# A change to a kernel

A Trainium2 kernel in Tile. Each change is traced through the code before it is run; then its result is given, and at the end why.

## The inputs

From the reference program:

~~~python
D_MODEL = 1024
BATCH = 1
SEQ = 256
DEPTH = 2
HEAD_DIM = 64
ATTN_BLOCK = 128
DIL_PATTERNS = ((128, 1), (512, 4), (2048, 16))
N_DIL = 3
DIL_HEADS = 6
CONV_WIDTH = 384
CONV_K = 3
NSA_Q_HEADS = 6
NSA_KV_HEADS = 2
NSA_GROUP = NSA_Q_HEADS // NSA_KV_HEADS
CMP_BLOCK = 32
CMP_STRIDE = 16
CMP_HIDDEN = 128
SEL_BLOCK = 64
N_SEL = 16
NSA_WINDOW = 512
N_NSA_BRANCH = 3
SWA_Q_HEADS = 6
SWA_KV_HEADS = 2
SWA_GROUP = SWA_Q_HEADS // SWA_KV_HEADS
SWA_WINDOW = 128
BRANCH_WIDTH = 384
N_BRANCH = 4
D_FF = 2816
N_EXPERTS = 8
TOP_K = 2
D_FF_EXPERT = 3584
PLE_DIM = 256
LN_EPS = 1e-5
ALPHA = (2 * DEPTH) ** 0.25
BETA = (8 * DEPTH) ** -0.25
NEG_INF = -1e30
DIL_WIDTH = N_DIL * DIL_HEADS * HEAD_DIM
NSA_KV_WIDTH = NSA_KV_HEADS * HEAD_DIM
SWA_KV_WIDTH = SWA_KV_HEADS * HEAD_DIM
N_IN = sum(COLUMN_SIZES)
kernel_name = 'hybrid_dilated_conv_nsa_swa_moe_deepnorm'
~~~

The reference program's inputs, by name, type and shape:

~~~text
x: float32 [1, 256, 1024]
p: float32 [2, 1, 256, 256]
w_in: float32 [2, 1024, 6418]
conv_w: float32 [2, 3, 384]
cmp_pos: float32 [2, 2, 32, 64]
cmp_w1: float32 [2, 2, 2048, 128]
cmp_b1: float32 [2, 2, 128]
cmp_w2: float32 [2, 2, 128, 64]
cmp_b2: float32 [2, 2, 64]
sinks: float32 [2, 6]
w_branch: float32 [2, 4, 384, 1024]
w_merge_gate: float32 [2, 4, 1024, 1024]
b_merge_gate: float32 [2, 4, 1024]
w_out: float32 [2, 1024, 1024]
ln_mix_g: float32 [2, 1024]
ln_mix_b: float32 [2, 1024]
ffn_w_gate: float32 [1, 1024, 2816]
ffn_w_up: float32 [1, 1024, 2816]
ffn_w_down: float32 [1, 2816, 1024]
w_router: float32 [1, 1024, 8]
b_router: float32 [1, 8]
moe_w_gate: float32 [1, 8, 1024, 3584]
moe_w_up: float32 [1, 8, 1024, 3584]
moe_w_down: float32 [1, 8, 3584, 1024]
ple_w: float32 [2, 256, 1024]
ple_gate_w: float32 [2, 1024, 1024]
ple_gate_b: float32 [2, 1024]
ln_ffn_g: float32 [2, 1024]
ln_ffn_b: float32 [2, 1024]
~~~

## The kernel

This version passes the check below. Parts that the changes do not touch are left out, as marked.

~~~python
from contextlib import ExitStack
import concourse.bass as bass
import concourse.tile as tile
from concourse import mybir
from concourse.masks import make_identity
F32 = mybir.dt.float32
F32R = mybir.dt.float32r
BF16 = mybir.dt.bfloat16
I32 = mybir.dt.int32
AF = mybir.ActivationFunctionType
ALU = mybir.AluOpType
AX = mybir.AxisListType
PSUM = bass.MemoryType.PSUM
P = 128
S = 256
NT = S // P
D = 1024
KD = D // P
DEPTH = 2
NF = 2816 // P
NE = 8
FE = 3584
NFB = FE // 512
NVC = 260
NV = 6 * NVC
WCOL = 4 * NVC
ALPHA = (2 * DEPTH) ** 0.25
EPS = 1e-5
BIG = 1e30
GELU_C = 0.7978845608028654
PP_CONV, PP_POS, PP_B1, PP_B2K, PP_BM, PP_N = 0, 9, 41, 43, 44, 76
RW_GM, RW_BM, RW_GF, RW_BF, RW_PB, RW_V2, RW_SK, RW_N = 0, 1024, 2048, 3072, 4096, 5120, 5184, 5190
def build(ctx, tc, d):
    nc = tc.nc
    v, sc, te, gp = nc.vector, nc.scalar, nc.tensor, nc.gpsimd
    sb = ctx.enter_context(tc.tile_pool(name="sb", bufs=1))
    NRAW, NWS = 7, 3
    def stile(shape, dt, tag, bufs=1, pool=sb):
        return pool.tile(shape, dt, tag=tag, name=tag, bufs=bufs)
    ident = stile([P, P], F32, "ident")
    make_identity(nc, ident)
    ones_bf = stile([P, P], BF16, "ones_bf")
    v.memset(ones_bf, 1.0)
    mhalf = stile([P, 2], F32, "mhalf")
    v.memset(mhalf, -0.5)
    def load(src, cols):
        raw = stile([P, WCOL], F32, "raw", NRAW)
        nc.sync.dma_start(raw[:, :cols], src)
        return raw
    def split_into(hi, lo, src):
        sc.copy(hi, src)
        v.tensor_tensor(lo, src, hi.bitcast(F32), ALU.subtract)
    def wsplit(src, cols):
        raw = load(src, cols)
        hi = stile([P, WCOL], F32R, "wh", NWS)
        lo = stile([P, WCOL], F32R, "wl", NWS)
        split_into(hi[:, :cols], lo[:, :cols], raw[:, :cols])
        return hi, lo
    def mm3(ps, a, b, asl, bsl, first, last):
        (ah, al), (bh, bl) = a, b
        te.matmul(ps, ah[asl], bh[bsl], start=first, stop=False)
        te.matmul(ps, ah[asl], bl[bsl], start=False, stop=False)
        te.matmul(ps, al[asl], bh[bsl], start=False, stop=last)
    def cs(c0, n):
        return (slice(None), slice(c0, c0 + n))
    def rows_tile(i, off, n, tag="row", bufs=2):
        t = stile([P, n], F32, tag, bufs)
        nc.sync.dma_start(t, d["rows"][i:i + 1, off:off + n].broadcast_to([P, n]))
        return t
    xt_h = stile([P, KD, S], F32R, "xth")
    xt_l = stile([P, KD, S], F32R, "xtl")
    x_tok = []
    def layer_norm(y, g, b, out):
        st = stile([P, 2, 6], F32, "lnst", 2)
        for c in range(2):
            v.bn_stats(st[:, c, :], y[:, c * 512:(c + 1) * 512])
        mv = stile([P, 2], F32, "lnmv", 2)
        v.bn_aggr(mv, st)
        r = stile([P, 2], F32, "lnr", 2)
        v.tensor_scalar(r[:, 0:1], mv[:, 1:2], EPS, None, ALU.add)
        gp.tensor_tensor(r[:, 1:2], r[:, 0:1], mhalf[:, 0:1], ALU.pow)
        v.tensor_scalar(out, y, mv[:, 0:1], r[:, 1:2], ALU.subtract, ALU.mult)
        v.tensor_tensor(out, out, g, ALU.mult)
        v.tensor_tensor(out, out, b, ALU.add)
    def to_xt(ps_pool, x, t, h, l):
        for q in range(2):
            ps = ps_pool.tile([P, 512], F32, tag="mm", name="mm", bufs=3)
            for c in range(4):
                k = 4 * q + c
                te.transpose(ps[:, c * P:(c + 1) * P], x[:, k * P:(k + 1) * P], ident)
            psv = ps.rearrange("p (c n) -> p c n", c=4)
            split_into(h[:, 4 * q:4 * q + 4, t * P:(t + 1) * P],
                       l[:, 4 * q:4 * q + 4, t * P:(t + 1) * P], psv)
    with tc.tile_pool(name="mixc", bufs=1) as cp, \
         tc.tile_pool(name="psa", bufs=1, space=PSUM) as pa:
        def mm_ps():
            return pa.tile([P, 512], F32, tag="mm", name="mm", bufs=3)
        def po_ps():
            return pa.tile([P, 512], F32, tag="po", name="po", bufs=1)
        def sc_ps():
            return pa.tile([P, 1024], F32, tag="sc", name="sc", bufs=2)
        for q in range(2):
            xr = stile([P, 4, S], F32, "x", 4)
            nc.sync.dma_start(xr, d["xt"][:, 4 * q:4 * q + 4, :])
            split_into(xt_h[:, 4 * q:4 * q + 4, :], xt_l[:, 4 * q:4 * q + 4, :], xr)
        for t in range(NT):
            xx = stile([P, D], F32, "x", 4)
            nc.sync.dma_start(xx, d["x"][t])
            x_tok.append(xx)
        ma0 = stile([P, 3, P], F32, "ma0", 1, cp)
        ma1 = stile([P, 3, S], F32, "ma1", 1, cp)
        mc1 = stile([P, S], F32, "mc1", 1, cp)
        md1 = stile([P, S], F32, "md1", 1, cp)
        mcmp = stile([P, 2, 16], F32, "mcmp", 1, cp)
        vis = stile([P, 1], F32, "vis", 1, cp)
        ii = stile([P, S], I32, "ii", 1, cp)
        ff = stile([P, S], F32, "ff", 1, cp)
        def keep(ap, n, base, step, cm, fill=BIG):
            gp.affine_select(ap, ap, pattern=[[step, n]], compare_op=ALU.is_ge, fill=fill, base=base,
                             channel_multiplier=cm)
        for m in (ma0, ma1, mc1, md1, mcmp):
            v.memset(m, 0.0)
        for g, mod in ((1, 4), (2, 16)):
            gp.iota(ii, pattern=[[-1, S]], base=S, channel_multiplier=1)
            v.tensor_scalar(ii, ii, mod - 1, None, ALU.bitwise_and)
            v.tensor_copy(ff, ii)
            v.tensor_scalar(ff, ff, 0.0, BIG, ALU.not_equal, ALU.mult)
            v.tensor_copy(ma0[:, g, :], ff[:, :P])
            v.tensor_copy(ma1[:, g, :], ff)
        for g in range(3):
            keep(ma0[:, g, :], P, 0, -1, 1)
            keep(ma1[:, g, :], S, P, -1, 1)
        keep(ma1[:, 0, :], S, 0, 1, -1)
        keep(mc1, S, P, -1, 1)
        keep(md1, S, P, -1, 1)
        keep(md1, S, -1, 1, -1)
        for t in range(NT):
            keep(mcmp[:, t, :], 16, t * P - 31, -16, 1)
        v.memset(vis, 1.0)
        keep(vis, 1, -31, 0, 1, fill=0.0)
        for i in range(DEPTH):
            with tc.tile_pool(name=f"mix{i}", bufs=1) as mp:
                pp = stile([P, PP_N], F32, "pp", 1, mp)
                nc.sync.dma_start(pp, d["pp"][i])
                bmh = stile([P, 32], F32, "bmh", 1, mp)
                v.tensor_scalar(bmh, pp[:, PP_BM:PP_BM + 32], 0.5, None, ALU.mult)
                small = rows_tile(i, RW_V2, RW_N - RW_V2, "small", 1)
                b2v = small[:, :64]
                nsk = stile([P, 6], F32, "nsk", 1, mp)
# ... lines 150 to 153 left out
                def zmm():
                    f = zidx[0]
                    zidx[0] += 1
                    w = wsplit(d["wz"][i, f], 1024)
                    ps = mm_ps()
                    for k in range(KD):
                        mm3(ps[:, :S], w, (xt_h, xt_l), cs(k * P, P), (slice(None), k), k == 0, k == KD - 1)
                    return ps
                def ztile(scale=None, tag="za", bufs=16, off=0, width=S):
                    ps = zmm()
                    z = stile([P, width], F32, tag, bufs, mp)
                    if scale is None:
                        v.tensor_copy(z[:, off:off + S], ps[:, :S])
                    else:
                        sc.mul(z[:, off:off + S], ps[:, :S], scale)
                    return z
                NSC = -0.125
                za = {}
                def z_a(j):
                    for g in range(3):
                        za["q", g, j] = ztile(NSC)
                        za["k", g, j] = ztile()
                vt = stile([P, NT, NV], F32, "vt", 1, mp)
                def z_v():
                    for c in range(6):
                        pst = [mm_ps() for _ in range(NT)]
                        for half in range(2):
                            w = wsplit(d["wv"][i, 2 * c + half], WCOL)
                            for kk in range(4):
                                k = 4 * half + kk
                                for t in range(NT):
                                    mm3(pst[t][:, :NVC], (xt_h, xt_l), w, (slice(None), k, slice(t * P, t * P + P)),
                                        cs(kk * NVC, NVC), k == 0, k == KD - 1)
                        for t in range(NT):
                            (sc.copy if t else v.tensor_copy)(vt[:, t, c * NVC:(c + 1) * NVC], pst[t][:, :NVC])
                def branch_out(ps, hi, lo, scale):
                    sc.mul(hi, ps, scale)
                    v.scalar_tensor_tensor(lo, ps, scale, hi.bitcast(F32), ALU.mult, ALU.subtract)
                def new_branch():
                    return [(stile([P, S], F32R, "brh", 9, mp), stile([P, S], F32R, "brl", 9, mp)) for _ in range(3)]
                def soft_tile():
                    return stile([P, 3 * S], F32, "ms", 2, mp)
                def pt_tile():
                    return stile([P, 3 * S], F32, "pt", 2, mp)
                def sm(n):
                    return stile([P, n], F32, f"sm{n}", 6, mp)
# ... lines 200 to 267 left out
                        f = stile([P, 2, 272], F32, "pt", 2, mp)
# ... lines 269 to 273 left out
                        g = stile([P, 16, 2, 16], F32, "ms", 2, mp)
# ... lines 275 to 317 left out
                def nsa_gates():
                    w = load(d["wgn"][i], KD * 18)
                    hi = stile([P, WCOL], F32R, "wh", NWS)
                    lo = stile([P, WCOL], F32R, "wl", NWS)
                    split_into(hi[:, :KD * 18], lo[:, :KD * 18], w[:, :KD * 18])
                    ps = mm_ps()
                    for k in range(KD):
                        mm3(ps[:18, :S], (hi, lo), (xt_h, xt_l), cs(k * 18, 18), (slice(None), k), k == 0, k == KD - 1)
                    gz = stile([18, S], F32, "gz", 1, mp)
                    sc.activation(gz, ps[:18, :S], AF.Tanh, scale=0.5)
                    ps = mm_ps()
                    gt = stile([P, NT, 3, 6], F32, "gtok", 1, mp)
                    for t in range(NT):
                        te.transpose(ps[:, t * 18:t * 18 + 18], gz[:, t * P:(t + 1) * P], ident[:18, :18])
                    v.tensor_scalar(gt.rearrange("p t b h -> p (t b h)"), ps[:, :36], 1.0, None, ALU.add)
                    v.tensor_scalar(gt[:, 0, 0, :], gt[:, 0, 0, :], vis, None, ALU.mult)
                    return gt
                def attn_c(br, zq, zs, zw, vc, gt):
                    for j in range(3):
                        for t in range(NT):
# ... lines 338 to 376 left out
                def conv(br):
                    for j in range(3):
                        gb, gc, hb = (ztile() for _ in range(3))
                        u = stile([P, S + 2], F32, "cu", 2, mp)
                        v.memset(u[:, 0:2], 0.0)
                        v.tensor_tensor(u[:, 2:], gc, hb, ALU.mult)
                        y = stile([P, S], F32, "cy", 2, mp)
                        cw = pp[:, PP_CONV + 3 * j:PP_CONV + 3 * j + 3]
                        v.tensor_scalar(y, u[:, 0:S], cw[:, 0:1], None, ALU.mult)
                        v.scalar_tensor_tensor(y, u[:, 1:S + 1], cw[:, 1:2], y, ALU.mult, ALU.add)
                        v.scalar_tensor_tensor(y, u[:, 2:S + 2], cw[:, 2:3], y, ALU.mult, ALU.add)
                        v.tensor_tensor(y, y, gb, ALU.mult)
                        branch_out(y, br[j][0], br[j][1], 0.5)
                merged = stile([P, KD, S], F32, "merged", 1, mp)
                m_split = [None] * KD
                def gates(m):
                    gs = []
                    for j in range(KD):
                        w = wsplit(d["wmg"][i, m, j], 1024)
                        ps = mm_ps()
                        for k in range(KD):
                            mm3(ps[:, :S], w, (xt_h, xt_l), cs(k * P, P), (slice(None), k), k == 0, k == KD - 1)
                        g = stile([P, S], F32, "gt", 10, mp)
                        sc.activation(g, ps[:, :S], AF.Tanh, bias=bmh[:, m * 8 + j:m * 8 + j + 1], scale=0.5)
                        gs.append(g)
                    return gs
                def merge(m, br, gs, first, last):
                    for jp in range(4):
                        w = wsplit(d["wbr"][i, m, jp], 768)
                        for j2 in range(2):
                            j = 2 * jp + j2
                            ps = mm_ps()
                            for k in range(3):
                                mm3(ps[:, :S], w, br[k], cs((j2 * 3 + k) * P, P), cs(0, S), k == 0, k == 2)
                            dst = merged[:, j, :] if first else gs[j]
                            v.scalar_tensor_tensor(dst, gs[j], 1.0, ps[:, :S], ALU.add, ALU.mult)
                            if not first:
                                gp.tensor_tensor(merged[:, j, :], merged[:, j, :], gs[j], ALU.add)
                            if last:
                                hi = stile([P, S], F32R, "za", 16, mp)
                                lo = stile([P, S], F32R, "za", 16, mp)
                                split_into(hi, lo, merged[:, j, :])
                                m_split[j] = (hi, lo)
# ... lines 420 to 429 left out
                sc.activation(zs[:, 0:16], psk[:, 0:16], AF.Identity, bias=pp[:, PP_B2K:PP_B2K + 1], scale=0.5)
                attn_a(2, br_a)
                zw = ztile(None, "zc", 8)
                zqc = [ztile(NSC, "zc", 8) for _ in range(3)]
                gt = nsa_gates()
                zk = ztile(None, "zc", 8)
                zqd = [ztile(NSC, "zc", 8) for _ in range(3)]
                gs = gates(0)
                merge(0, br_a, gs, True, False)
                br_c = new_branch()
                attn_c(br_c, zqc, zs, zw, vc, gt)
                br_d = new_branch()
                attn_d(br_d, zqd, zk)
                br_b = new_branch()
                conv(br_b)
                gs = gates(1)
                merge(1, br_b, gs, False, False)
                gs = gates(2)
                merge(2, br_c, gs, False, False)
                gs = gates(3)
                merge(3, br_d, gs, False, True)
                def tok_proj(pss, n, wsrc, act, tag=None):
                    for k in range(n):
                        w = wsplit(wsrc(k), 1024)
                        for t in range(NT):
                            for c in range(2):
                                a, sl = act(k, t)
                                mm3(pss[t][:, c * 512:(c + 1) * 512], a, w, sl, cs(c * 512, 512), k == 0, k == n - 1)
                pso = [sc_ps() for _ in range(NT)]
                tok_proj(pso, KD, lambda k: d["wo"][i, k], lambda k, t: (m_split[k], cs(t * P, P)))
                praw = stile([P, 2, S], F32, "praw", 1, mp)
                nc.sync.dma_start(praw, d["pt"][i])
                ph = stile([P, 2, S], F32R, "ph", 1, mp)
                pl = stile([P, 2, S], F32R, "pl", 1, mp)
                sc.mul(ph, praw, 0.5)
                v.scalar_tensor_tensor(pl, praw, 0.5, ph.bitcast(F32), ALU.mult, ALU.subtract)
                wp = [wsplit(d["wple"][i, k], 1024) for k in range(2)]
                pw = []
                for t in range(NT):
                    pw.append([])
                    for c in range(2):
                        ps = mm_ps()
                        for k in range(2):
                            mm3(ps, (ph, pl), wp[k], (slice(None), k, slice(t * P, t * P + P)), cs(c * 512, 512),
                                k == 0, k == 1)
                        o = stile([P, 512], F32, "ms" if c else "pt", 2, mp)
                        sc.copy(o, ps)
                        pw[t].append(o)
                g1 = rows_tile(i, RW_GM, D)
                b1 = rows_tile(i, RW_BM, D)
                x_new = []
                for t in range(NT):
                    xn = stile([P, D], F32, "x", 4)
                    v.scalar_tensor_tensor(xn, x_tok[t], ALPHA, pso[t], ALU.mult, ALU.add)
                    layer_norm(xn, g1, b1, xn)
                    to_xt(pa, xn, t, xt_h, xt_l)
                    x_new.append(xn)
                x_tok = x_new
                if i % 2 == 1:
                    route = moe_route(tc, d, stile, mm_ps, x_tok, xt_h, xt_l, split_into, mm3, ident, ones_bf)
                psg = [sc_ps() for _ in range(NT)]
                tok_proj(psg, KD, lambda k: d["wpg"][i, k],
                         lambda k, t: ((xt_h, xt_l), (slice(None), k, slice(t * P, t * P + P))))
                pb = rows_tile(i, RW_PB, D)
                res = []
                for t in range(NT):
                    u = stile([P, D], F32, "x", 4)
                    v.tensor_tensor(u, psg[t], pb, ALU.add)
                    sc.activation(u, u, AF.Tanh, scale=0.5)
                    for c in range(2):
                        cc = cs(c * 512, 512)
                        v.scalar_tensor_tensor(u[cc], u[cc], 1.0, pw[t][c], ALU.add, ALU.mult)
                    v.scalar_tensor_tensor(u, x_tok[t], ALPHA, u, ALU.mult, ALU.add)
                    res.append(u)
                if i % 2 == 0:
                    j = i // 2
                    psd = [sc_ps() for _ in range(NT)]
                    def gate_up(f):
                        pair = []
                        for nm in ("fg", "fu"):
                            w = wsplit(d[nm][j, f], 1024)
                            ps = mm_ps()
                            for k in range(KD):
                                mm3(ps[:, :S], w, (xt_h, xt_l), cs(k * P, P), (slice(None), k), k == 0, k == KD - 1)
                            pair.append(ps)
                        hs = stile([P, S], F32, "gt", 10, mp)
                        sc.activation(hs, pair[0][:, :S], AF.Silu)
                        v.tensor_tensor(hs, hs, pair[1][:, :S], ALU.mult)
                        hi = stile([P, S], F32R, "za", 16, mp)
                        lo = stile([P, S], F32R, "za", 16, mp)
                        split_into(hi, lo, hs)
                        return hi, lo
                    def down(f, h):
                        w = wsplit(d["fd"][j, f], 1024)
                        for t in range(NT):
                            for c in range(2):
                                mm3(psd[t][:, c * 512:(c + 1) * 512], h, w, cs(t * P, P), cs(c * 512, 512), f == 0,
                                    f == NF - 1)
                    prev = None
                    for f in range(NF):
                        h = gate_up(f)
                        if prev is not None:
                            down(f - 1, prev)
                        prev = h
                    down(NF - 1, prev)
                    g2 = rows_tile(i, RW_GF, D)
                    b2 = rows_tile(i, RW_BF, D)
                    x_new = []
                    for t in range(NT):
                        xn = res[t]
                        v.tensor_tensor(xn, xn, psd[t], ALU.add)
                        layer_norm(xn, g2, b2, xn)
                        to_xt(pa, xn, t, xt_h, xt_l)
                        x_new.append(xn)
                    x_tok = x_new
    moe(tc, d, stile, res, route, split_into, wsplit, mm3, ident)
    g2 = rows_tile(DEPTH - 1, RW_GF, D)
    b2 = rows_tile(DEPTH - 1, RW_BF, D)
    for t in range(NT):
        xn = res[t]
        layer_norm(xn, g2, b2, xn)
        nc.sync.dma_start(d["out"][t * P:(t + 1) * P, :], xn)
def moe_route(tc, d, stile, mm_ps, x_tok, xt_h, xt_l, split_into, mm3, ident, ones_bf):
    nc = tc.nc
    v, sc, te, gp = nc.vector, nc.scalar, nc.tensor, nc.gpsimd
    ut = stile([P, P], BF16, "ut")
    v.memset(ut, 1.0)
    gp.affine_select(ut, ut, pattern=[[1, P]], compare_op=ALU.is_gt, fill=0.0, base=0, channel_multiplier=-1)
    slots = stile([P, P], F32, "slots")
    gp.iota(slots, pattern=[[1, P]], base=0, channel_multiplier=0, allow_small_or_imprecise_dtypes=True)
# ... lines 560 to 566 left out
    ps = mm_ps()
# ... lines 568 to 572 left out
    ps = mm_ps()
# ... lines 574 to 579 left out
    gp.iota(idx, pattern=[[0, NT], [1, NE]], base=-NE, channel_multiplier=0, allow_small_or_imprecise_dtypes=True)
# ... lines 581 to 610 left out
    ps = mm_ps()
# ... lines 612 to 621 left out
    v.tensor_reduce(cmax, ps[:, 2 * NE:3 * NE], AX.X, ALU.max)
    cmi = stile([P, 1], I32, "cmi")
    v.tensor_copy(cmi, cmax)
    return dict(comb=comb, rank=rank, cmi=cmi, x=x_tok, slots=slots, idx=idx)
def moe(tc, d, stile, acc, r, split_into, wsplit, mm3, ident):
    nc = tc.nc
    v, sc, te, gp = nc.vector, nc.scalar, nc.tensor, nc.gpsimd
    comb, rank, slots = r["comb"], r["rank"], r["slots"]
    with tc.tile_pool(name="moe", bufs=1) as mp, tc.tile_pool(name="psb", bufs=1, space=PSUM) as pb:
        xh = stile([P, NT, D], F32R, "xh", 1, mp)
        xl = stile([P, NT, D], F32R, "xl", 1, mp)
        for t in range(NT):
            split_into(xh[:, t, :], xl[:, t, :], r["x"][t])
        def ax():
            return pb.tile([P, 512], F32, tag="ax", name="ax", bufs=2)
        def onehot(dst, rk):
            v.tensor_scalar(dst, slots, rk, None, ALU.is_equal)
        def gather(pm, n):
            eh = stile([P, KD, n], F32R, "xeh", 2, mp)
            el = stile([P, KD, n], F32R, "xel", 2, mp)
            for k in range(KD):
                ps = ax()
                for c, src in enumerate((xh, xl)):
                    for t in range(NT):
                        te.matmul(ps[:, c * n:(c + 1) * n], src[:, t, k * P:(k + 1) * P], pm[:, t, :],
                                  start=(t == 0), stop=(t == NT - 1))
                sc.copy(eh[:, k, :], ps[:, 0:n])
                v.tensor_copy(el[:, k, :], ps[:, n:2 * n])
            return eh, el
        def transpose_onehot(pm, off):
            pt = stile([P, S], F32R, "pt", 3, mp)
            ps = ax()
            for t in range(NT):
                te.transpose(ps[:, t * P:(t + 1) * P], pm[:, t, off:off + P].bitcast(F32), ident)
            sc.copy(pt, ps[:, :S])
            return pt
        def gate_up(xe, off, src, f):
            pg = pb.tile([P, 512], F32, tag="gu", name="gu", bufs=4)
            pu = pb.tile([P, 512], F32, tag="gu", name="gu", bufs=4)
            for kk in range(4):
                for nm, ps in (("mg", pg), ("mu", pu)):
                    w = wsplit(src(nm, f * 4 + kk), 1024)
                    for a in range(2):
                        k = 2 * kk + a
                        mm3(ps, xe, w, (slice(None), k, slice(off, off + P)), (slice(None), slice(a * 512, a * 512 + 512)),
                            k == 0, k == KD - 1)
            h = stile([P, 512], F32, "h", 2, mp)
            sc.activation(h, pg, AF.Silu)
            v.tensor_tensor(h, h, pu, ALU.mult)
            return h
        def down(dn, h, src, f):
            ps = ax()
            for a in range(4):
                te.transpose(ps[:, a * P:(a + 1) * P], h[:, a * P:(a + 1) * P], ident)
            hh = stile([P, 512], F32R, "hh", 2, mp)
            hl = stile([P, 512], F32R, "hl", 2, mp)
            split_into(hh, hl, ps)
            for a in range(4):
                n = 4 * f + a
                w = wsplit(src("md", n), 1024)
                for c in range(2):
                    mm3(dn[:, c * 512:(c + 1) * 512], (hh, hl), w, (slice(None), slice(a * P, a * P + P)),
                        (slice(None), slice(c * 512, c * 512 + 512)), n == 0, n == 4 * NFB - 1)
        def finish(dn, pt, wcol):
            yh = stile([P, D], F32R, "yh", 1, mp)
            yl = stile([P, D], F32R, "yl", 1, mp)
            for c in range(2):
                cc = (slice(None), slice(c * 512, c * 512 + 512))
                split_into(yh[cc], yl[cc], dn[cc])
            for t in range(NT):
                for c in range(2):
                    cc = (slice(None), slice(c * 512, c * 512 + 512))
                    ps = ax()
                    te.matmul(ps, pt[:, t * P:(t + 1) * P], yh[cc], start=True, stop=False)
                    te.matmul(ps, pt[:, t * P:(t + 1) * P], yl[cc], start=False, stop=True)
                    v.scalar_tensor_tensor(acc[t][cc], ps, wcol(t), acc[t][cc], ALU.mult, ALU.add)
        def new_dn():
            return pb.tile([P, D], F32, tag="dn", name="dn", bufs=1)
        def static_src(e):
            return lambda nm, n: d[nm][e, n]
        pending = None
        for ep in range(NE // 2):
            pm = stile([P, NT, 2 * P], F32R, "pm", 2, mp)
            for s in range(2):
                for t in range(NT):
                    onehot(pm[:, t, s * P:(s + 1) * P], rank[:, t, 2 * ep + s:2 * ep + s + 1])
            xe = gather(pm, 2 * P)
            for s in range(2):
                e = 2 * ep + s
                pt = transpose_onehot(pm, s * P)
                src = static_src(e)
                dn = None
                for f in range(NFB):
                    h = gate_up(xe, s * P, src, f)
                    if pending is not None:
                        pending()
                    if f == 0:
                        dn = new_dn()
                    def pending(dn=dn, h=h, src=src, f=f, pt=pt, e=e):
                        down(dn, h, src, f)
                        if f == NFB - 1:
                            finish(dn, pt, lambda t: comb[:, t, e:e + 1])
# ... lines 724 to 727 left out
        with tc.If(most > P):
            with tc.For_i(0, NE, 1) as e:
# ... lines 730 to 739 left out
                v.tensor_reduce(wc, prod, AX.X, ALU.add)
                pm = stile([P, NT, 2 * P], F32R, "pm", 2, mp)
                for t in range(NT):
                    onehot(pm[:, t, 0:P], rk[:, t:t + 1])
                xe = gather(pm[:, :, 0:P], P)
                pt = transpose_onehot(pm, 0)
                def src(nm, n):
                    return d[nm][bass.ds(e, 1), n].rearrange("o p c -> p (o c)")
                dn = new_dn()
                for f in range(NFB):
                    h = gate_up(xe, 0, src, f)
# ... lines 751 to 753 left out
def _layout(a):
    import numpy as np
    f = {k: np.asarray(x) for k, x in a.items()}
    def kt(w, n):
        *lead, k, m = w.shape
        return w.reshape(*lead, k // P, P, m).swapaxes(-3, -2).reshape(*lead, P, k // P * m)
    def ktiles(w):
        *lead, k, m = w.shape
        w = w.reshape(*lead, k // P, P, m // P, P)
        n = len(lead)
        w = w.transpose(*range(n), n + 2, n + 1, n, n + 3)
        return w.reshape(*lead, m // P, P, k)
# ... lines 766 to 772 left out
    def span(nm, c, n):
        return np.arange(off[nm] + c, off[nm] + c + n)
    def pair(nm, j):
        return np.concatenate([span(nm, j * 64, 64), span(nm, (3 + j) * 64, 64)])
    def za(j):
        return [span(nm, (g * 6 + 2 * j) * 64, P) for g in range(3) for nm in ("qa", "ka")]
    feats = za(0) + za(1) + za(2)
# ... lines 780 to 812 left out
    for nm, src in (("mg", "moe_w_gate"), ("mu", "moe_w_up")):
# ... lines 814 to 832 left out
def kernel(**inputs):
# ... lines 834 to 839 left out
    for k, a in arrays.items():
        d[k] = nc.dram_tensor(f"in_{k}", a.shape, mybir.dt.from_np(a.dtype), kind="ExternalInput").ap()
    d["out"] = nc.dram_tensor("out_0", (S, D), F32, kind="ExternalOutput").ap()
# ... lines 843 to 847 left out
~~~

## The check

Each version is built for the chip and then run in the instruction-level simulator with its race detector on. The run must end, and the outputs must be finite and agree with the reference within bounds. A version can fail by a data race, a semaphore race, a deadlock, NaN or inf, wrong values, a read of memory that it has not written, or a refusal by the build. The simulator fills memory that was never written with NaN and refuses most reads of bytes that still belong to an earlier tile. Tile gives a tile its slot at its first write; tiles of one tag take their slots in the order in which the code first writes them, while other ready work may be reordered; a deadlock over slots is found when the kernel is built.

## Change 1, to the kernel above

~~~diff
--- before.py
+++ after.py
@@ -34,7 +34,7 @@
     nc = tc.nc
     v, sc, te, gp = nc.vector, nc.scalar, nc.tensor, nc.gpsimd
     sb = ctx.enter_context(tc.tile_pool(name="sb", bufs=1))
-    NRAW, NWS = 7, 3
+    NRAW, NWS, NGT = 5, 4, 14
     def stile(shape, dt, tag, bufs=1, pool=sb):
         return pool.tile(shape, dt, tag=tag, name=tag, bufs=bufs)
     ident = stile([P, P], F32, "ident")
@@ -63,6 +63,18 @@
         te.matmul(ps, al[asl], bh[bsl], start=False, stop=last)
     def cs(c0, n):
         return (slice(None), slice(c0, c0 + n))
+    def tok_proj(pss, n, wsrc, act, lag):
+        ws = {}
+        for k0 in range(n + lag):
+            for t in range(NT):
+                k = k0 - t * lag
+                if not 0 <= k < n:
+                    continue
+                if k not in ws:
+                    ws[k] = wsplit(wsrc(k), 1024)
+                for c in range(2):
+                    a, sl = act(k, t)
+                    mm3(pss[t][:, c * 512:(c + 1) * 512], a, ws[k], sl, cs(c * 512, 512), k == 0, k == n - 1)
     def rows_tile(i, off, n, tag="row", bufs=2):
         t = stile([P, n], F32, tag, bufs)
         nc.sync.dma_start(t, d["rows"][i:i + 1, off:off + n].broadcast_to([P, n]))
@@ -70,29 +82,29 @@
     xt_h = stile([P, KD, S], F32R, "xth")
     xt_l = stile([P, KD, S], F32R, "xtl")
     x_tok = []
-    def layer_norm(y, g, b, out):
+    def layer_norm(y, g, b, fill, done=None):
         st = stile([P, 2, 6], F32, "lnst", 2)
         for c in range(2):
+            fill(c)
             v.bn_stats(st[:, c, :], y[:, c * 512:(c + 1) * 512])
         mv = stile([P, 2], F32, "lnmv", 2)
         v.bn_aggr(mv, st)
         r = stile([P, 2], F32, "lnr", 2)
-        v.tensor_scalar(r[:, 0:1], mv[:, 1:2], EPS, None, ALU.add)
+        gp.tensor_scalar(r[:, 0:1], mv[:, 1:2], EPS, None, ALU.add)
         gp.tensor_tensor(r[:, 1:2], r[:, 0:1], mhalf[:, 0:1], ALU.pow)
-        v.tensor_scalar(out, y, mv[:, 0:1], r[:, 1:2], ALU.subtract, ALU.mult)
-        v.tensor_tensor(out, out, g, ALU.mult)
-        v.tensor_tensor(out, out, b, ALU.add)
-    def to_xt(ps_pool, x, t, h, l):
-        for q in range(2):
-            ps = ps_pool.tile([P, 512], F32, tag="mm", name="mm", bufs=3)
-            for c in range(4):
-                k = 4 * q + c
-                te.transpose(ps[:, c * P:(c + 1) * P], x[:, k * P:(k + 1) * P], ident)
-            psv = ps.rearrange("p (c n) -> p c n", c=4)
-            split_into(h[:, 4 * q:4 * q + 4, t * P:(t + 1) * P],
-                       l[:, 4 * q:4 * q + 4, t * P:(t + 1) * P], psv)
-    with tc.tile_pool(name="mixc", bufs=1) as cp, \
-         tc.tile_pool(name="psa", bufs=1, space=PSUM) as pa:
+        v.scalar_tensor_tensor(y, y, mv[:, 0:1], g, ALU.subtract, ALU.mult)
+        for c in range(2):
+            cc = cs(c * 512, 512)
+            v.scalar_tensor_tensor(y[cc], y[cc], r[:, 1:2], b[cc], ALU.mult, ALU.add)
+            if done is not None:
+                done(c)
+    def to_xt(ps, x, t, q):
+        for c in range(4):
+            k = 4 * q + c
+            te.transpose(ps[:, c * P:(c + 1) * P], x[:, k * P:(k + 1) * P], ident)
+        split_into(xt_h[:, 4 * q:4 * q + 4, t * P:(t + 1) * P], xt_l[:, 4 * q:4 * q + 4, t * P:(t + 1) * P],
+                   ps.rearrange("p (c n) -> p c n", c=4))
+    with tc.tile_pool(name="psa", bufs=1, space=PSUM) as pa:
         def mm_ps():
             return pa.tile([P, 512], F32, tag="mm", name="mm", bufs=3)
         def po_ps():
@@ -101,45 +113,43 @@
             return pa.tile([P, 1024], F32, tag="sc", name="sc", bufs=2)
         for q in range(2):
             xr = stile([P, 4, S], F32, "x", 4)
-            nc.sync.dma_start(xr, d["xt"][:, 4 * q:4 * q + 4, :])
-            split_into(xt_h[:, 4 * q:4 * q + 4, :], xt_l[:, 4 * q:4 * q + 4, :], xr)
-        for t in range(NT):
-            xx = stile([P, D], F32, "x", 4)
-            nc.sync.dma_start(xx, d["x"][t])
-            x_tok.append(xx)
-        ma0 = stile([P, 3, P], F32, "ma0", 1, cp)
-        ma1 = stile([P, 3, S], F32, "ma1", 1, cp)
-        mc1 = stile([P, S], F32, "mc1", 1, cp)
-        md1 = stile([P, S], F32, "md1", 1, cp)
-        mcmp = stile([P, 2, 16], F32, "mcmp", 1, cp)
-        vis = stile([P, 1], F32, "vis", 1, cp)
-        ii = stile([P, S], I32, "ii", 1, cp)
-        ff = stile([P, S], F32, "ff", 1, cp)
-        def keep(ap, n, base, step, cm, fill=BIG):
-            gp.affine_select(ap, ap, pattern=[[step, n]], compare_op=ALU.is_ge, fill=fill, base=base,
-                             channel_multiplier=cm)
-        for m in (ma0, ma1, mc1, md1, mcmp):
-            v.memset(m, 0.0)
-        for g, mod in ((1, 4), (2, 16)):
-            gp.iota(ii, pattern=[[-1, S]], base=S, channel_multiplier=1)
-            v.tensor_scalar(ii, ii, mod - 1, None, ALU.bitwise_and)
-            v.tensor_copy(ff, ii)
-            v.tensor_scalar(ff, ff, 0.0, BIG, ALU.not_equal, ALU.mult)
-            v.tensor_copy(ma0[:, g, :], ff[:, :P])
-            v.tensor_copy(ma1[:, g, :], ff)
-        for g in range(3):
-            keep(ma0[:, g, :], P, 0, -1, 1)
-            keep(ma1[:, g, :], S, P, -1, 1)
-        keep(ma1[:, 0, :], S, 0, 1, -1)
-        keep(mc1, S, P, -1, 1)
-        keep(md1, S, P, -1, 1)
-        keep(md1, S, -1, 1, -1)
-        for t in range(NT):
-            keep(mcmp[:, t, :], 16, t * P - 31, -16, 1)
-        v.memset(vis, 1.0)
-        keep(vis, 1, -31, 0, 1, fill=0.0)
+            for a in range(0, 4, 2):
+                k = 4 * q + a
+                nc.sync.dma_start(xr[:, a:a + 2, :], d["xt"][:, k:k + 2, :])
+                split_into(xt_h[:, k:k + 2, :], xt_l[:, k:k + 2, :], xr[:, a:a + 2, :])
         for i in range(DEPTH):
             with tc.tile_pool(name=f"mix{i}", bufs=1) as mp:
+                ma0 = stile([P, 3, P], F32, "ma0", 1, mp)
+                ma1 = stile([P, 3, S], F32, "ma1", 1, mp)
+                mc1 = stile([P, S], F32, "mc1", 1, mp)
+                md1 = stile([P, S], F32, "md1", 1, mp)
+                mcmp = stile([P, 2, 16], F32, "mcmp", 1, mp)
+                vis = stile([P, 1], F32, "vis", 1, mp)
+                ii = stile([P, S], I32, "cu", 2, mp)
+                ff = stile([P, S], F32, "cy", 2, mp)
+                def keep(ap, n, base, step, cm, fill=BIG):
+                    gp.affine_select(ap, ap, pattern=[[step, n]], compare_op=ALU.is_ge, fill=fill, base=base,
+                                     channel_multiplier=cm)
+                for m in (ma0, ma1, mc1, md1, mcmp):
+                    v.memset(m, 0.0)
+                for g, mod in ((1, 4), (2, 16)):
+                    gp.iota(ii, pattern=[[-1, S]], base=S, channel_multiplier=1)
+                    v.tensor_scalar(ii, ii, mod - 1, None, ALU.bitwise_and)
+                    v.tensor_copy(ff, ii)
+                    v.tensor_scalar(ff, ff, 0.0, BIG, ALU.not_equal, ALU.mult)
+                    v.tensor_copy(ma0[:, g, :], ff[:, :P])
+                    v.tensor_copy(ma1[:, g, :], ff)
+                for g in range(3):
+                    keep(ma0[:, g, :], P, 0, -1, 1)
+                    keep(ma1[:, g, :], S, P, -1, 1)
+                keep(ma1[:, 0, :], S, 0, 1, -1)
+                keep(mc1, S, P, -1, 1)
+                keep(md1, S, P, -1, 1)
+                keep(md1, S, -1, 1, -1)
+                for t in range(NT):
+                    keep(mcmp[:, t, :], 16, t * P - 31, -16, 1)
+                v.memset(vis, 1.0)
+                keep(vis, 1, -31, 0, 1, fill=0.0)
                 pp = stile([P, PP_N], F32, "pp", 1, mp)
                 nc.sync.dma_start(pp, d["pp"][i])
                 bmh = stile([P, 32], F32, "bmh", 1, mp)
@@ -190,7 +200,7 @@
                     sc.mul(hi, ps, scale)
                     v.scalar_tensor_tensor(lo, ps, scale, hi.bitcast(F32), ALU.mult, ALU.subtract)
                 def new_branch():
-                    return [(stile([P, S], F32R, "brh", 9, mp), stile([P, S], F32R, "brl", 9, mp)) for _ in range(3)]
+                    return [(stile([P, S], F32R, "brh", 12, mp), stile([P, S], F32R, "brl", 12, mp)) for _ in range(3)]
                 def soft_tile():
                     return stile([P, 3 * S], F32, "ms", 2, mp)
                 def pt_tile():
@@ -396,7 +406,7 @@
                         ps = mm_ps()
                         for k in range(KD):
                             mm3(ps[:, :S], w, (xt_h, xt_l), cs(k * P, P), (slice(None), k), k == 0, k == KD - 1)
-                        g = stile([P, S], F32, "gt", 10, mp)
+                        g = stile([P, S], F32, "gt", NGT, mp)
                         sc.activation(g, ps[:, :S], AF.Tanh, bias=bmh[:, m * 8 + j:m * 8 + j + 1], scale=0.5)
                         gs.append(g)
                     return gs
@@ -434,8 +444,6 @@
                 gt = nsa_gates()
                 zk = ztile(None, "zc", 8)
                 zqd = [ztile(NSC, "zc", 8) for _ in range(3)]
-                gs = gates(0)
-                merge(0, br_a, gs, True, False)
                 br_c = new_branch()
                 attn_c(br_c, zqc, zs, zw, vc, gt)
                 br_d = new_branch()
@@ -443,20 +451,22 @@
                 br_b = new_branch()
                 conv(br_b)
                 gs = gates(1)
-                merge(1, br_b, gs, False, False)
+                merge(1, br_b, gs, True, False)
+                gs = gates(0)
+                merge(0, br_a, gs, False, False)
                 gs = gates(2)
                 merge(2, br_c, gs, False, False)
                 gs = gates(3)
                 merge(3, br_d, gs, False, True)
-                def tok_proj(pss, n, wsrc, act, tag=None):
-                    for k in range(n):
-                        w = wsplit(wsrc(k), 1024)
-                        for t in range(NT):
-                            for c in range(2):
-                                a, sl = act(k, t)
-                                mm3(pss[t][:, c * 512:(c + 1) * 512], a, w, sl, cs(c * 512, 512), k == 0, k == n - 1)
+                if i == 0:
+                    for t in range(NT):
+                        xx = stile([P, D], F32, "x", 4)
+                        nc.sync.dma_start(xx, d["x"][t])
+                        x_tok.append(xx)
+                rows = [rows_tile(i, o, D) for o in (RW_GM, RW_BM)]
                 pso = [sc_ps() for _ in range(NT)]
-                tok_proj(pso, KD, lambda k: d["wo"][i, k], lambda k, t: (m_split[k], cs(t * P, P)))
+                tok_proj(pso, KD, lambda k: d["wo"][i, k], lambda k, t: (m_split[k], cs(t * P, P)), 2)
+            with tc.tile_pool(name=f"chan{i}", bufs=1) as mp:
                 praw = stile([P, 2, S], F32, "praw", 1, mp)
                 nc.sync.dma_start(praw, d["pt"][i])
                 ph = stile([P, 2, S], F32R, "ph", 1, mp)
@@ -472,25 +482,24 @@
                         for k in range(2):
                             mm3(ps, (ph, pl), wp[k], (slice(None), k, slice(t * P, t * P + P)), cs(c * 512, 512),
                                 k == 0, k == 1)
-                        o = stile([P, 512], F32, "ms" if c else "pt", 2, mp)
+                        o = stile([P, 512], F32, "hl" if c else "hh", 2, mp)
                         sc.copy(o, ps)
                         pw[t].append(o)
-                g1 = rows_tile(i, RW_GM, D)
-                b1 = rows_tile(i, RW_BM, D)
                 x_new = []
                 for t in range(NT):
                     xn = stile([P, D], F32, "x", 4)
-                    v.scalar_tensor_tensor(xn, x_tok[t], ALPHA, pso[t], ALU.mult, ALU.add)
-                    layer_norm(xn, g1, b1, xn)
-                    to_xt(pa, xn, t, xt_h, xt_l)
+                    def fill(c):
+                        cc = cs(c * 512, 512)
+                        v.scalar_tensor_tensor(xn[cc], x_tok[t][cc], ALPHA, pso[t][cc], ALU.mult, ALU.add)
+                    layer_norm(xn, *rows, fill, lambda c: to_xt(po_ps() if c else mm_ps(), xn, t, c))
                     x_new.append(xn)
                 x_tok = x_new
                 if i % 2 == 1:
                     route = moe_route(tc, d, stile, mm_ps, x_tok, xt_h, xt_l, split_into, mm3, ident, ones_bf)
+                pb = rows_tile(i, RW_PB, D)
                 psg = [sc_ps() for _ in range(NT)]
                 tok_proj(psg, KD, lambda k: d["wpg"][i, k],
-                         lambda k, t: ((xt_h, xt_l), (slice(None), k, slice(t * P, t * P + P))))
-                pb = rows_tile(i, RW_PB, D)
+                         lambda k, t: ((xt_h, xt_l), (slice(None), k, slice(t * P, t * P + P))), 0)
                 res = []
                 for t in range(NT):
                     u = stile([P, D], F32, "x", 4)
@@ -504,6 +513,7 @@
                 if i % 2 == 0:
                     j = i // 2
                     psd = [sc_ps() for _ in range(NT)]
+                    LAG = 4
                     def gate_up(f):
                         pair = []
                         for nm in ("fg", "fu"):
@@ -512,43 +522,48 @@
                             for k in range(KD):
                                 mm3(ps[:, :S], w, (xt_h, xt_l), cs(k * P, P), (slice(None), k), k == 0, k == KD - 1)
                             pair.append(ps)
-                        hs = stile([P, S], F32, "gt", 10, mp)
+                        hs = stile([P, S], F32, "hs", 2, mp)
                         sc.activation(hs, pair[0][:, :S], AF.Silu)
                         v.tensor_tensor(hs, hs, pair[1][:, :S], ALU.mult)
-                        hi = stile([P, S], F32R, "za", 16, mp)
-                        lo = stile([P, S], F32R, "za", 16, mp)
+                        hi = stile([P, S], F32R, "fh", LAG + 3, mp)
+                        lo = stile([P, S], F32R, "fl", LAG + 3, mp)
                         split_into(hi, lo, hs)
                         return hi, lo
-                    def down(f, h):
-                        w = wsplit(d["fd"][j, f], 1024)
-                        for t in range(NT):
-                            for c in range(2):
-                                mm3(psd[t][:, c * 512:(c + 1) * 512], h, w, cs(t * P, P), cs(c * 512, 512), f == 0,
-                                    f == NF - 1)
-                    prev = None
-                    for f in range(NF):
-                        h = gate_up(f)
-                        if prev is not None:
-                            down(f - 1, prev)
-                        prev = h
-                    down(NF - 1, prev)
-                    g2 = rows_tile(i, RW_GF, D)
-                    b2 = rows_tile(i, RW_BF, D)
+                    hs, wd = {}, {}
+                    def down(f, t):
+                        if not 0 <= f < NF:
+                            return
+                        if t == 0:
+                            raw = load(d["fd"][j, f], 1024)
+                            wd[f] = [stile([P, D], F32R, n, LAG + 2, mp) for n in ("dh", "dl")]
+                            split_into(*wd[f], raw[:, :D])
+                        for c in range(2):
+                            mm3(psd[t][:, c * 512:(c + 1) * 512], hs[f], wd[f], cs(t * P, P), cs(c * 512, 512),
+                                f == 0, f == NF - 1)
+                    for f in range(NF + 1 + LAG):
+                        if f < NF:
+                            hs[f] = gate_up(f)
+                        if f == NF:
+                            rows = [rows_tile(i, o, D) for o in (RW_GF, RW_BF)]
+                        down(f - 1, 0)
+                        down(f - 1 - LAG, 1)
                     x_new = []
                     for t in range(NT):
                         xn = res[t]
-                        v.tensor_tensor(xn, xn, psd[t], ALU.add)
-                        layer_norm(xn, g2, b2, xn)
-                        to_xt(pa, xn, t, xt_h, xt_l)
+                        def fill(c):
+                            cc = cs(c * 512, 512)
+                            v.tensor_tensor(xn[cc], xn[cc], psd[t][cc], ALU.add)
+                        layer_norm(xn, *rows, fill, lambda c: to_xt(po_ps() if c else mm_ps(), xn, t, c))
                         x_new.append(xn)
                     x_tok = x_new
-    moe(tc, d, stile, res, route, split_into, wsplit, mm3, ident)
-    g2 = rows_tile(DEPTH - 1, RW_GF, D)
-    b2 = rows_tile(DEPTH - 1, RW_BF, D)
-    for t in range(NT):
-        xn = res[t]
-        layer_norm(xn, g2, b2, xn)
-        nc.sync.dma_start(d["out"][t * P:(t + 1) * P, :], xn)
+                else:
+                    moe(tc, d, mp, stile, res, route, split_into, load, (NRAW, NWS), mm3, ident, (pa, mm_ps, po_ps, sc_ps),
+                        (xt_h, xt_l))
+                    rows = [rows_tile(i, o, D) for o in (RW_GF, RW_BF)]
+                    for t in range(NT):
+                        xn = res[t]
+                        layer_norm(xn, *rows, lambda c: None, lambda c: nc.sync.dma_start(
+                            d["out"][t * P:(t + 1) * P, c * 512:(c + 1) * 512], xn[:, c * 512:(c + 1) * 512]))
 def moe_route(tc, d, stile, mm_ps, x_tok, xt_h, xt_l, split_into, mm3, ident, ones_bf):
     nc = tc.nc
     v, sc, te, gp = nc.vector, nc.scalar, nc.tensor, nc.gpsimd
@@ -623,22 +638,42 @@
     cmi = stile([P, 1], I32, "cmi")
     v.tensor_copy(cmi, cmax)
     return dict(comb=comb, rank=rank, cmi=cmi, x=x_tok, slots=slots, idx=idx)
-def moe(tc, d, stile, acc, r, split_into, wsplit, mm3, ident):
+def moe(tc, d, mp, stile, acc, r, split_into, load, bufs, mm3, ident, ps_pools, xt):
     nc = tc.nc
     v, sc, te, gp = nc.vector, nc.scalar, nc.tensor, nc.gpsimd
     comb, rank, slots = r["comb"], r["rank"], r["slots"]
-    with tc.tile_pool(name="moe", bufs=1) as mp, tc.tile_pool(name="psb", bufs=1, space=PSUM) as pb:
+    pa, mm_ps, po_ps, sc_ps = ps_pools
+    NRAW, NWS = bufs
+    NMR = 12
+    count = [0]
+    def wsplit(src, cols):
+        n = count[0] % (NMR + NRAW)
+        count[0] += 1
+        if n < NMR:
+            raw = stile([P, D], F32, "mraw", NMR, mp)
+            nc.sync.dma_start(raw, src)
+        else:
+            raw = load(src, D)
+        hi = stile([P, WCOL], F32R, "wh", NWS)
+        lo = stile([P, WCOL], F32R, "wl", NWS)
+        split_into(hi[:, :D], lo[:, :D], raw[:, :D])
+        return hi, lo
+    if True:
         xh = stile([P, NT, D], F32R, "xh", 1, mp)
         xl = stile([P, NT, D], F32R, "xl", 1, mp)
         for t in range(NT):
             split_into(xh[:, t, :], xl[:, t, :], r["x"][t])
         def ax():
-            return pb.tile([P, 512], F32, tag="ax", name="ax", bufs=2)
+            return sc_ps()
         def onehot(dst, rk):
             v.tensor_scalar(dst, slots, rk, None, ALU.is_equal)
-        def gather(pm, n):
-            eh = stile([P, KD, n], F32R, "xeh", 2, mp)
-            el = stile([P, KD, n], F32R, "xel", 2, mp)
+        def gather(pm, n, odd):
+            if odd:
+                eh = stile([P, KD, n], F32R, "xth")
+                el = stile([P, KD, n], F32R, "xtl")
+            else:
+                eh = stile([P, KD, n], F32R, "xeh", 1, mp)
+                el = stile([P, KD, n], F32R, "xel", 1, mp)
             for k in range(KD):
                 ps = ax()
                 for c, src in enumerate((xh, xl)):
@@ -656,8 +691,8 @@
             sc.copy(pt, ps[:, :S])
             return pt
         def gate_up(xe, off, src, f):
-            pg = pb.tile([P, 512], F32, tag="gu", name="gu", bufs=4)
-            pu = pb.tile([P, 512], F32, tag="gu", name="gu", bufs=4)
+            pg = mm_ps()
+            pu = mm_ps()
             for kk in range(4):
                 for nm, ps in (("mg", pg), ("mu", pu)):
                     w = wsplit(src(nm, f * 4 + kk), 1024)
@@ -670,7 +705,7 @@
             v.tensor_tensor(h, h, pu, ALU.mult)
             return h
         def down(dn, h, src, f):
-            ps = ax()
+            ps = po_ps()
             for a in range(4):
                 te.transpose(ps[:, a * P:(a + 1) * P], h[:, a * P:(a + 1) * P], ident)
             hh = stile([P, 512], F32R, "hh", 2, mp)
@@ -683,20 +718,22 @@
                     mm3(dn[:, c * 512:(c + 1) * 512], (hh, hl), w, (slice(None), slice(a * P, a * P + P)),
                         (slice(None), slice(c * 512, c * 512 + 512)), n == 0, n == 4 * NFB - 1)
         def finish(dn, pt, wcol):
-            yh = stile([P, D], F32R, "yh", 1, mp)
-            yl = stile([P, D], F32R, "yl", 1, mp)
+            yh = stile([P, D], F32R, "x", 4)
+            yl = stile([P, D], F32R, "x", 4)
             for c in range(2):
                 cc = (slice(None), slice(c * 512, c * 512 + 512))
                 split_into(yh[cc], yl[cc], dn[cc])
             for t in range(NT):
                 for c in range(2):
                     cc = (slice(None), slice(c * 512, c * 512 + 512))
-                    ps = ax()
+                    if c == 0:
+                        pss = ax()
+                    ps = pss[cc]
                     te.matmul(ps, pt[:, t * P:(t + 1) * P], yh[cc], start=True, stop=False)
                     te.matmul(ps, pt[:, t * P:(t + 1) * P], yl[cc], start=False, stop=True)
                     v.scalar_tensor_tensor(acc[t][cc], ps, wcol(t), acc[t][cc], ALU.mult, ALU.add)
         def new_dn():
-            return pb.tile([P, D], F32, tag="dn", name="dn", bufs=1)
+            return sc_ps()
         def static_src(e):
             return lambda nm, n: d[nm][e, n]
         pending = None
@@ -705,7 +742,7 @@
             for s in range(2):
                 for t in range(NT):
                     onehot(pm[:, t, s * P:(s + 1) * P], rank[:, t, 2 * ep + s:2 * ep + s + 1])
-            xe = gather(pm, 2 * P)
+            xe = gather(pm, 2 * P, ep % 2 == 1)
             for s in range(2):
                 e = 2 * ep + s
                 pt = transpose_onehot(pm, s * P)
@@ -741,7 +778,7 @@
                 pm = stile([P, NT, 2 * P], F32R, "pm", 2, mp)
                 for t in range(NT):
                     onehot(pm[:, t, 0:P], rk[:, t:t + 1])
-                xe = gather(pm[:, :, 0:P], P)
+                xe = gather(pm[:, :, 0:P], P, False)
                 pt = transpose_onehot(pm, 0)
                 def src(nm, n):
                     return d[nm][bass.ds(e, 1), n].rearrange("o p c -> p (o c)")
~~~

### Trace

1. The hunks, in order.
- `NRAW, NWS, NGT = 5, 4, 14`: depths of tags "raw", "wh"/"wl" and "gt".
- `tok_proj` moves up and gains `lag`, with weights kept in `ws`.
- `layer_norm` gains `fill`/`done`, reorders its arithmetic and puts the epsilon add on `gp`. `to_xt` now does one half per call, on a PSUM tile given to it.
- `xt` loads are split in two. Masks move into each `mix{i}` pool, and `ii`/`ff` take tags "cu"/"cy".
- "brh"/"brl" go from 9 to 12. Merge order becomes 1, 0, 2, 3. The `x` load moves after the merges.
- A `chan{i}` pool holds everything after the output projection. `pw` uses tags "hh"/"hl".
- The dense FFN gets `LAG = 4` with tags "hs", "fh", "fl", "dh", "dl".
- `moe` runs inside `chan1` on the `psa` PSUM tags, with "mraw", "xth"/"xtl" for odd pairs, and "x" for `yh`/`yl`.

2. Space. "raw" plus "wh"/"wl" was 7×4160 + 6×4160 = 54080 bytes, and is now 5×4160 + 8×4160 = 54080, the same. In the mix pool the branches add 6144 and "gt" 4096, while `praw`, `ph`, `pl` (6144) and `ii`, `ff` (2048) leave. The net growth is 2048 bytes. The printed tags total about 96.5 KB in `sb` and 109 KB in mix, below the roughly 208 KiB (212992 bytes) that the Trainium skill's SBUF page gives as usable. Some tags in attention, compression and routing are left out, so an exact total cannot be formed and a little doubt remains.

3. `chan1` in bytes: `praw`/`ph`/`pl` 6144, "hh"/"hl" 8192, `xh`/`xl` 16384, "xeh"/"xel" 16384, "pm" 2×2048 = 4096, "pt" 3072, "h" 4096, "mraw" 49152. That is 107520, no larger than mix. `chan0` has "dh"/"dl" 6×4096×2 = 49152 and "fh"/"fl" 14336, so it is smaller.

4. `tok_proj` with lag 2, n = 8. At k0=0 and 1 only t=0 works, on weights 0 and 1. At k0=2, t=0 uses `ws[2]` and t=1 uses `ws[0]`. At k0=4, `ws[4]` needs the slot of `ws[0]`, whose last read was at k0=2. Three weights are live among four slots. At k0=8 and 9 t=0 is skipped and t=1 finishes 6 and 7. Each t sees `k == 0` once as start and `k == n - 1` once as stop. With lag 0 it is the old loop.

5. `layer_norm`. Is the value the same? `(y - mean) * g`, then `(y * r) + b`, equals the old (y−mean)·r·g+b. Each `fill(c)` except the final norm's `lambda c: None` writes a half before `bn_stats` reads that half. `gp.tensor_scalar` reads `mv` and writes `r` in SBUF, with no PSUM operand. Its successor, the `pow` on the same engine, reads the same partitions, hence the same core's share. The one cross-engine edge, `r` to the vector instruction, is a tile dependency.

6. Closures: `fill` and the `done` lambda name `xn`, `t`, `x_tok`, but are called inside the same trip, before `x_tok = x_new`. `gate_up` has its own local `hs`, while `down` reads the outer dictionary `hs`, assigned before the first call. Both resolve.

7. Transposes: `to_xt(po_ps() if c else mm_ps(), ...)` uses a [P,512] tile, one bank. `done(0)` covers columns 0–511, which are k=0..3; `done(1)` covers k=4..7. The half being transposed has just been finished, so no unfinished value enters `xt_h`.

8. Masks: `ii` and `ff` are each one tile, reused in both trips of g, so only one of two "cu" and "cy" slots is taken. `conv` later writes [P,258] and [P,256] there, after the masks. The max size per tag covers both. The masks are rebuilt in layer 1 before attention, so no read precedes their writes.

9. Branches and merges. `br_a`, `br_c`, `br_d`, `br_b` are all live by `gates(1)`: 4×3 = 12 pairs, 12 slots, exactly enough. `merge(1, ..., True, False)` writes all eight `merged[:, j, :]`, and `merge(0)` then adds, so `merged` is initialised first. "gt": gates(1) takes 8, gates(0) takes 6 more, and its last two wait for reads by merge(1), which precede it. No cycle. "za" at the last merge takes 16 tiles, after `conv` has released its own.

10. "x" order: two `xr`, two `xx`, two `xn`, two `u`, then layer 1's two `xn` and two `u`. `xn` in layer 1 reuses layer 0's `xn`, dead after the residual. `u` reuses layer 0's `res`, dead after `fill`. "row": GM, BM, then PB after the norms, then GF, BF; every waiter's predecessor reads come earlier in the code.

11. Dense FFN, NF=22. Trip 0 has `gate_up(0)` only. Trip 1 loads `wd[0]` and runs t=0. Trip 5 runs `down(4, 0)` and `down(0, 1)`. Five `wd` are live and six slots exist. `hs[f]` lives from trip f to f+5, six live of seven. The last trip, 26, runs `down(25, 0)`, which returns, and `down(21, 1)`, which stops the sum. Both `psd` tiles fill "sc" after `psg` is consumed; gate_up uses "mm", so no slot is wanted that only later work frees.

12. MoE PSUM: mm 3 + po 1 + sc 2×2 banks = 8. Could `dn` and `ax` deadlock on two "sc" slots? At a change of expert, `dn` is in one slot; `transpose_onehot` or gather uses the other and releases it. The pending finish drains `dn` into `yh`/`yl`, uses two `ax` tiles, and only afterwards is the next `dn` first written, in the following pending call. No `ax` falls between `new_dn` and that write. `pg`, `pu` and a third "mm" slot rotate behind the Silu and multiply; `down` transposes in "po", freed by `split_into`. No circular wait appears.

13. `finish`: `pss` is taken at c=0, and `pss[cc]` puts c=0 and c=1 in separate banks, each with its own start. `yh`/`yl` are written to "x": `res` holds two slots, and the old `x_tok` slots are free after the `xh`/`xl` split and the residual. The next finish waits only for earlier matmuls.

14. "xth"/"xtl" for odd ep: with n=256, [P,8,256] F32R equals the original shape. The old `xt_h` has its last reads in `moe_route` and `psg`, before `moe`. ep=3 waits for ep=1's gate_up reads. Even pairs use "xeh" with one slot: ep=2 waits for ep=0, which is earlier. `pending` does not hold `xe`, so this closes.

15. `pw` in "hh"/"hl": four tiles, two per tag, read when `u` is multiplied, before moe's first `hh`. `count` gives 12 "mraw" then 5 "raw"; all are [P,1024] loads fully written before the split. In the conditional loop the printed calls match the new signatures; its remaining lines are left out.

16. The forecast. No printed line yields a fault. The riskiest access is `finish` taking "x" and "sc" slots while `acc` and `dn` live; it is closed by `split_into(xh[:, t, :], xl[:, t, :], r["x"][t])` freeing two "x" slots, and by `dn` being read before the `ax` tiles. The residual doubt is the mix pool's 2 KB growth against unseen tags. A pass is expected.

Verdict before the run: it passes the check (chance of passing: 83 in 100).

### Result

The version passed the check.

## Why change 1 passed

A near version deadlocked:

~~~text
DeadlockException: Deadlock detected!
Tile row_4676 (needed by I-4677, InstDMACopy from kernel.py::80) is waiting for a slot of tag 'row' (without tag= or offset=, a tile's tag is its name) of pool 'sb' (bufs=2); all of that tag's slots are held by row_4412, row_4414.
Tile cy_2841 (needed by I-2842, InstTensorScalarPtr from kernel.py::395) is waiting for a slot of tag 'cy' (without tag= or offset=, a tile's tag is its name) of pool 'mix0' (bufs=2); all of that tag's slots are held by cy_2623, cy_2732.
[cut]
~~~

From that version to this one:

~~~diff
--- before.py
+++ after.py
@@ -126,6 +126,6 @@
                 mcmp = stile([P, 2, 16], F32, "mcmp", 1, mp)
                 vis = stile([P, 1], F32, "vis", 1, mp)
-                ii = stile([P, S], I32, "ii", 1, mp)
-                ff = stile([P, S], F32, "ff", 1, mp)
+                ii = stile([P, S], I32, "cu", 2, mp)
+                ff = stile([P, S], F32, "cy", 2, mp)
                 def keep(ap, n, base, step, cm, fill=BIG):
                     gp.affine_select(ap, ap, pattern=[[step, n]], compare_op=ALU.is_ge, fill=fill, base=base,
@@ -201,5 +201,5 @@
                     v.scalar_tensor_tensor(lo, ps, scale, hi.bitcast(F32), ALU.mult, ALU.subtract)
                 def new_branch():
-                    return [(stile([P, S], F32R, "brh", 9, mp), stile([P, S], F32R, "brl", 9, mp)) for _ in range(3)]
+                    return [(stile([P, S], F32R, "brh", 12, mp), stile([P, S], F32R, "brl", 12, mp)) for _ in range(3)]
                 def soft_tile():
                     return stile([P, 3 * S], F32, "ms", 2, mp)
~~~

The change moves `merge(0, br_a, ...)` from before `br_c = new_branch()` to after `merge(1, br_b, ...)`. `br_a`, `br_c`, `br_d` and `br_b` are then all live when `conv(br_b)` writes: 4 × 3 = 12 tiles of "brh" and 12 of "brl". What keeps this right is `stile([P, S], F32R, "brh", 12, mp), stile([P, S], F32R, "brl", 12, mp)`. In the kernel before the change, 9 of each sufficed, because `merge(0)` had read `br_a` before `br_b` needed slots.

The near version kept 9. `br_a`'s slots are freed only by the matmuls of `merge(0)`. These write "mm" tiles that come in the code after those of `merge(1)`, and tiles of one tag are first written in code order; the matmuls of `merge(1)` need `br_b`. So `branch_out(y, br[j][0], br[j][1], 0.5)` cannot take a slot, and its `y` stays held. The message shows this downstream: `cy_2841` waits while `cy_2623` and `cy_2732` hold both "cy" slots, likely `conv`'s j=2 behind j=0 and 1. The waiting "row" tile is likely a consequence too, the held rows awaiting a later norm. The visible part of the cut message names no "brh" tile, so that link comes from the code.

The deciding rules are that a tile gets a slot at its first write and that tiles of one tag are first written in code order, both stated under "The check", and that a tile waits while earlier tiles of its tag hold all the slots, as the message shows.

On a chip. No chip run of this version is shown, and a pass in the simulator leaves that open.

The trace in hindsight. Step 9 decided it: it counts twelve live pairs against twelve slots, which is the margin the near version lacked. Step 16 ranks `finish` as riskiest instead, though the branch slots have no spare.

Step 5 is false in "The one cross-engine edge, `r` to the vector instruction": `mv`, written by `v.bn_aggr` and read by `gp.tensor_scalar`, is another, and Tile tracks it as well.

Steps 2 and 3 rest on a mix total that left-out lines prevent forming; the pass settles that the pools fit. Step 2 is also wrong to count `ii` and `ff` as leaving the mix pool, and step 16 repeats its 2 KB: they were in `mixc`, whose masks moved into mix, so the net of 2048 bytes holds for `mixc` and mix together. Step 14 places the last reads of `xt_h` partly in `moe_route`, and step 15 covers the conditional loop; both rest partly on left-out lines.

To carry over. When a reordering of consumers delays the release of one group of tiles past the first write of another group of the same tag, count all the tiles live at that write against the tag's `bufs`, and check that no release depends on the waiting write.
